# A change to a kernel

A Trainium2 kernel in raw Bass. Each change is traced through the code before it is run; then its result is given, and at the end why.

## The inputs

From the reference program:

~~~python
D_MODEL = 1024
BATCH = 1
SEQ = 256
DEPTH = 2
HEAD_DIM = 64
MIX_WIDTH = D_MODEL
DIFF_WIDTH = MIX_WIDTH // 2
DIFF_HEADS = DIFF_WIDTH // (2 * HEAD_DIM)
SWA_WIDTH = MIX_WIDTH - DIFF_WIDTH
SWA_Q_HEADS = SWA_WIDTH // HEAD_DIM
SWA_KV_HEADS = 2
SWA_GROUP = SWA_Q_HEADS // SWA_KV_HEADS
WINDOW = 128
BLOCK = 128
D_FF = ((8 * D_MODEL // 3 + 127) // 128) * 128
ROPE_THETA = 10000.0
ALPHA = (2.0 * DEPTH) ** 0.25
BETA = (8.0 * DEPTH) ** -0.25
LN_EPS = 1e-5
RMS_EPS = 1e-5
DQ = DIFF_HEADS * 2 * HEAD_DIM
DK = DIFF_HEADS * 2 * HEAD_DIM
DV = DIFF_HEADS * 2 * HEAD_DIM
SQ = SWA_Q_HEADS * HEAD_DIM
SK = SWA_KV_HEADS * HEAD_DIM
SV = SWA_KV_HEADS * HEAD_DIM
IN_COLS = DQ + DK + DV + SQ + SK + SV
CHUNK = 64
D_A = D_MODEL // 2
S5_H = 16
S5_G = D_A // S5_H
S5_P = 64
DT_MIN = 1e-3
DT_MAX = 1e-1
D_B = D_MODEL - D_A
POOL_WINDOWS = (2, 4, 8, 16)
POOL_GROUPS = len(POOL_WINDOWS)
POOL_C = D_B // POOL_GROUPS
SB_HEADS = 16
SB_HEAD_DIM = D_MODEL // SB_HEADS
TOP_K = 2
def setup_inputs(seed=0):
    out = dict(first_inputs(seed))
    for name, value in second_inputs(seed + 1).items():
        if name != "x":
            out[name + "_2"] = value
    return out
def setup_inputs(seed=0):
    import zlib
    import numpy as np
    out = dict(_drawn_inputs(seed))
    spreads = {}
    factors = {'swa_sink': 8.0,
     's5_lambda_re_2': 8.0,
     's5_b_im_2': 2.894,
     's5_c_re_2': 2.69,
     's5_c_im_2': 3.368,
     'ln_ffn_g_2': 3.963}
    for name, (base, spread) in spreads.items():
        noise = np.random.default_rng([zlib.crc32(name.encode()), seed]).standard_normal(out[name].shape)
        drawn = base * np.exp(spread * noise) if base else spread * noise
        out[name] = jnp.asarray(drawn.astype(out[name].dtype))
    for name, factor in factors.items():
        out[name] = (out[name] * factor).astype(out[name].dtype)
    return out
~~~

## The kernel

This version passes the check below. Parts that the changes do not touch are left out, as marked.

~~~python
import math
from contextlib import ExitStack, contextmanager
import numpy as np
import concourse.bass as bass
from concourse import mybir
ALU = mybir.AluOpType
ACT = mybir.ActivationFunctionType
F32 = mybir.dt.float32
F32R = mybir.dt.float32r
I32 = mybir.dt.int32
AX_X = mybir.AxisListType.X
P = 128
T = 256
# ... lines 14 to 16 left out
DEPTH = 2
# ... lines 18 to 25 left out
HD = 64
SCALE = HD ** -0.5
# ... lines 28 to 31 left out
N_EXPERTS = 16
# ... lines 33 to 54 left out
SLOTS = 64
# ... lines 56 to 66 left out
class Tally:
    def __init__(self, engine):
        self.engine, self.n, self.term = engine, {}, {}
    def __call__(self, sem, k=1):
# ... lines 71 to 75 left out
    def loop(self, rounds, per_round):
        start = {id(s): self.n.get(id(s), 0) for s, _ in per_round}
        before = dict(self.n)
# ... lines 79 to 84 left out
        for key, n in self.n.items():
            assert key in start or n == before.get(key), "a semaphore waited for, but not named"
        self.term = {}
def program(nc, a, out):
    with ExitStack() as ctx:
# ... lines 90 to 93 left out
        def sem(name):
            return ctx.enter_context(nc.semaphore(name))
# ... lines 96 to 105 left out
        ident = sb("ident", [P, P])
# ... lines 107 to 113 left out
        causal = sb("causal", [P, T])
# ... lines 115 to 120 left out
        before = sb("before", [P, N_EXPERTS, N_EXPERTS])
        half_pi = sb("half_pi", [P, 1])
        position = sb("position", [P, TT], I32)
        work = nc.alloc_sbuf_tensor_at("work", [P, 14336], F32, offset=WORK_AT)
# ... lines 125 to 130 left out
        h_bank = [bank(f"h{t}") for t in range(TT)]
# ... lines 132 to 153 left out
        tile_taken = sem("tile_taken")
        dve_link = sem("dve_link")
# ... lines 156 to 166 left out
        scores_ready = sem("scores_ready")
        neg_ready = sem("neg_ready")
        exp_ready = sem("exp_ready")
        prob_ready = sem("prob_ready")
        prob_turned = sem("prob_turned")
        pt_ready = sem("pt_ready")
        pv_done = sem("pv_done")
        swa_out = sem("swa_out")
        squares = sem("squares")
# ... lines 176 to 184 stand in the diff
        s5_dve = sem("s5_dve")
        wide_ready = sem("wide_ready")
        wide_turned = sem("wide_turned")
        wide_copied = sem("wide_copied")
        turns_ready = sem("turns_ready")
# ... lines 190 to 270 left out
        def carve(tensor, at, *dims):
            n = int(np.prod(dims))
            v = tensor[:, at:at + n]
            if len(dims) == 1:
                return v
            names = "abcd"[:len(dims)]
            return v.rearrange(f"p ({' '.join(names)}) -> p {' '.join(names)}",
                               **{k: d for k, d in zip(names[1:], dims[1:])})
# ... lines 279 to 284 left out
        rot = carve(work, 10496, 2, 512)
        e1 = carve(work, 11520, 2, 2, T)
        p1 = carve(work, 12544, 2, 2, T)
        pt1 = carve(work, 2048, 2, 512)
        mix = carve(work, 0, TT, D)
        qz2 = carve(work, 0, 8, 2, T)
# ... lines 291 to 301 stand in the diff
        c_t = carve(work, 5120, 2, 4, P)
        trig = [carve(work, at, 2, 4, T) for at in (6144, 2048)]
        pool_mat = carve(work, 12288, 4, TT, T)
        th = carve(work, 8192, 2, 4, T)
        m5 = carve(work, 10240, 2, 2, T)
        s5 = carve(work, 11264, 2, 2, T)
# ... lines 308 to 364 left out
        def _(pool):
            seen = Tally(pool)
            def link(ins):
                ins.then_inc(pool_link, 1)
                pool.wait_ge(pool_link, seen(pool_link))
            def load(dst, src, to=const_loaded):
                pool.dma_start(dst, src, allow_slow_non_contiguous=True).then_inc(to, 16)
# ... lines 372 to 377 left out
            pool.memset(ident[:, :], 0.0).then_inc(pool_link, 1)
            pool.wait_ge(pool_link, seen(pool_link))
            pool.affine_select(out=ident[:, :], in_=ident[:, :], compare_op=ALU.not_equal, fill=1.0, base=0,
# ... lines 381 to 389 left out
            pool.memset(causal[:, :], 0.0).then_inc(pool_link, 1)
            pool.memset(before[:, :, :], 1.0).then_inc(pool_link, 1)
# ... lines 392 to 396 left out
            pool.affine_select(out=causal[:, P:T], in_=causal[:, P:T], compare_op=ALU.is_gt, fill=FAR, base=0,
                               pattern=[[-1, P]], channel_multiplier=1).then_inc(const_made, 1)
            pool.affine_select(out=before[:, :, :], in_=before[:, :, :], compare_op=ALU.is_gt, fill=0.0, base=0,
                               pattern=[[1, N_EXPERTS], [-1, N_EXPERTS]], channel_multiplier=0).then_inc(const_made, 1)
            pool.memset(qz1, 0.0).then_inc(zeroed, 1)
            def split_low(first):
                for n in range(first, first + 4):
                    pool.wait_ge(hi_ready, n + 1)
                    pool.wait_ge(lo_ready, n)
                    pool.tensor_tensor(lo[n % RAW][:, :], raw[n % RAW][:, :], hi[n % RAW][:, :].bitcast(F32), ALU.subtract)\
# ... lines 407 to 459 left out
            pool.memset(qz2, 0.0).then_inc(zeroed, 1)
# ... lines 461 to 471 left out
        def _(pe):
# ... lines 473 to 556 left out
            def half_down(w, t, c, first, last):
                for k in range(2):
                    left = ht_hi[:, k, t * P:(t + 1) * P], ht_lo[:, k, t * P:(t + 1) * P]
# ... lines 560 to 571 left out
            def gated(ready):
# ... lines 573 to 576 left out
                first_tile(h_bank, half=first_half, second=lambda: turn_x(1, ready=ready))
# ... lines 578 to 585 left out
                for u in range(2):
                    gate_up.append(unit(4))
                    mm = four(h_bank[0][:, :], gate_up[u], u, 0)
                mm.then_inc(first_half, 1)
                before = unit(2)
                pe.wait_ge(ht_lo_ready, seen(ht_lo_ready))
                for c in range(2):
                    half_down(before, 0, c, False, False)
                turn_half(0, turn_bank[0])
                half_down(before, 1, 0, False, False)
# ... lines 596 to 599 left out
                for u in range(2):
                    four(h_bank[1][:, :], gate_up[u], u, 1).then_inc(unit_used, 1)
                half_down(before, 1, 1, False, False).then_inc(unit_used, 1)
                turn_half(1, h_bank[0])
# ... lines 604 to 607 left out
            def turn_rows(get, pairs, b0=0):
                for r in range(pairs):
# ... lines 610 to 612 left out
                    for m in range(2):
                        for t in range(TT):
                            mm = pe.transpose(turn_bank[b][:, m * T + t * P:m * T + (t + 1) * P], get(2 * r + m, t),
                                              ident[:, :])
# ... lines 617 to 626 left out
            def hybrid(l):
# ... lines 628 to 640 left out
                def scores(i):
# ... lines 642 to 645 left out
                    for c in range(2):
                        mm = pe.matmul(h_bank[i % 2][:, c * T:(c + 1) * T], qz1[:, i // 2, c, t * P:(t + 1) * P],
                                       kt1[:, k_tile, :], start=True, stop=True)
                    mm.then_inc(scores_ready, 1)
                def turn(i):
                    pe.wait_ge(prob_ready, seen(prob_ready))
                    for c in range(1 if i < 8 else 2):
                        for kt_ in range(2):
                            mm = pe.transpose(turn_bank[i % 2][:, c * T + kt_ * P:c * T + (kt_ + 1) * P],
                                              p1[:, i % 2, c, kt_ * P:(kt_ + 1) * P], ident[:, :])
                    mm.then_inc(prob_turned, 1)
                def pv(i):
                    pe.wait_ge(pt_ready, seen(pt_ready))
                    t = i % 2
                    for c in range(1 if i < 8 else 2):
                        if i < 8:
                            dst = y_bank[t][0][:, (i // 2) * P:(i // 2 + 1) * P]
                            cols = slice((i // 2) * P, (i // 2 + 1) * P)
                        else:
                            head = 2 * ((i - 8) // 2) + c
                            dst = y_bank[t][1][:, head * HD:(head + 1) * HD]
                            kv = head // (SWA_Q // 2)
                            cols = slice(512 + kv * HD, 512 + (kv + 1) * HD)
                        for kt_ in range(2):
                            mm = pe.matmul(dst, pt1[:, i % 2, c * T + kt_ * P:c * T + (kt_ + 1) * P], v1[:, kt_, cols],
# ... lines 671 to 676 left out
            def stick_breaking():
                for j in range(6):
                    (first_tile if j == 0 else tile)([y_bank[t][j % 2] for t in range(TT)])
                    if 1 <= j <= 4:
                        pe.wait_ge(row_ready, seen(row_ready, TT))
                        turn_rows(lambda m, t: qk_row[:, (j - 1) % 2, t, m * P:(m + 1) * P], 2)
                pe.wait_ge(tile_taken, seen(tile_taken, 2 * TT))
                banks = [y_bank[t][c] for t in range(TT) for c in range(2)]
# ... lines 685 to 694 stand in the diff
                    for c in range(2):
                        for k in range(i % 2 + 1):
                            mm = pe.transpose(turn_bank[i % 2][:, c * T + k * P:c * T + (k + 1) * P],
                                              w2[:, i % 2, c, k * P:(k + 1) * P], ident[:, :])
                    mm.then_inc(prob_turned, 1)
                def pv(i):
                    pe.wait_ge(pt_ready, seen(pt_ready))
                    pair, t = i // 2, i % 2
                    for c in range(2):
                        head = 2 * pair + c
                        at = (pair % 2) * T + t * P
                        for k in range(t + 1):
                            mm = pe.matmul(banks[pair // 2][HD * c:HD * c + HD, at:at + P],
                                           v2[:, k, head * HD:(head + 1) * HD],
# ... lines 709 to 715 stand in the diff
                first_tile([y_bank[t][0] for t in range(TT)])
                pe.wait_ge(wide_ready, 4)
                for r in range(4):
                    src = (bb_wide, c_wide)[r // 2]
                    if r >= 2:
                        pe.wait_ge(wide_copied, seen(wide_copied))
                    for c in range(4):
# ... lines 723 to 726 left out
                        mm = pe.transpose(turn_bank[r % 2][:, c * P:(c + 1) * P], block, ident[:, :])
# ... lines 728 to 740 left out
                def inputs(i):
# ... lines 742 to 744 left out
                    for ri in range(2):
                        mm = pe.matmul(h_bank[i % 2][:, ri * T:(ri + 1) * T], bb_t[32 * q:32 * q + 32, ri, c, :],
                                       ab_t[32 * q:32 * q + 32, c, :], start=True, stop=True)
                    mm.then_inc(bu_ready, 1)
                def outputs(i):
# ... lines 750 to 753 left out
                    for at, (left, right) in enumerate(terms):
                        mm = pe.matmul(y_bank[c // 2][c % 2][32 * q:32 * q + 32, 0:T],
                                       left[:, c, 32 * q:32 * q + 32], right, start=at == 0, stop=at == 3)
# ... lines 757 to 770 left out
                for m in range(4):
                    for k in range(4):
                        mm = mm3(pe, h_bank[m // 2][:, (m % 2) * T:(m % 2 + 1) * T],
# ... lines 774 to 779 left out
            def before_experts():
                def route(t):
                    pe.wait_ge(xt_lo_ready, seen(xt_lo_ready, 2))
                    for k in range(KD):
                        mm = mm3(pe, h_bank[t][:, 0:N_EXPERTS], xt_part(k, t), (rw_hi[:, k, :], rw_lo[:, k, :]),
# ... lines 785 to 801 left out
                for at, left, t, start, stop in products:
                    mm = pe.matmul(h_bank[0][:, at * N_EXPERTS:(at + 1) * N_EXPERTS], left, chosen[:, t], start=start,
# ... lines 804 to 808 left out
            def experts(l):
                pe.wait_ge(overflow_known, l + 1)
                pe.wait_ge(tile_taken, seen(tile_taken, TT))
                before = dict(seen.n)
                with pe.If(pe.value_load(overflow[0:1, 0:1], min_val=0, max_val=1) == 0):
                    gathered_experts(l)
                after, seen.n = seen.n, dict(before)
                with pe.Else():
                    whole_experts(l)
                for s in moe_loaded:
                    assert seen.n.get(id(s)) == after.get(id(s))
# ... lines 820 to 823 left out
            def gathered_experts(l):
# ... lines 825 to 853 left out
                def down_expert(e):
                    b = e % 2
                    pe.wait_ge(turned_ready[l], seen(turned_ready[l]))
                    for u in range(2):
                        w = moe_unit(l, e, 4 + u, 2)
                        for k in range(2):
                            left = turned[:, b, k * P + u * SLOTS:k * P + (u + 1) * SLOTS]
# ... lines 861 to 907 left out
            def whole_experts(l):
# ... lines 909 to 949 left out
                pe.transpose(turn_bank[0][:, 0:P], ident[:, :], ident[:, :]).then_inc(moe_out, 1)
# ... lines 951 to 964 left out
        def _(act):
            seen = Tally(act)
            n = [0]
            def link(ins):
                ins.then_inc(act_link, 1)
                act.wait_ge(act_link, seen(act_link))
# ... lines 971 to 984 left out
            def gated(aside=()):
                def silu(t):
                    act.activation(gate_act[:, t], h_bank[t][:, 0:HALF], ACT.Silu).then_inc(gate_ready, 1)
# ... lines 988 to 1032 left out
                high_half(1, h_bank[0])
# ... lines 1034 to 1042 left out
            def turned_rows(dsts):
                for r, dst in enumerate(dsts):
                    act.wait_ge(row_turned, seen(row_turned))
                    src = turn_bank[r % 2][:, :].rearrange("p (m t) -> p m t", m=2)
                    if len(dst.shape) == 3:
                        ins = act.activation(dst, src, ACT.Copy)
                    else:
                        for c in range(2):
                            rows = slice(HD * c, HD * c + HD)
                            ins = act.activation(dst[rows, :, c], src[rows], ACT.Copy)
                    ins.then_inc(col_ready, 1)
            def make_lambda():
# ... lines 1055 to 1057 left out
                act.activation(lam_e, lam_e, ACT.Exp).then_inc(lam_exps, 1)
            def make_rope():
                act.wait_ge(angles, seen(angles))
                act.activation(rope[:, 1], rope[:, 0], ACT.Sin).then_inc(act_link, 1)
                link(act.activation(rot[:, 0, 0:TT * HD].rearrange("p (t d) -> p t d", t=TT), rope[:, 0], ACT.Abs))
                act.wait_ge(act_link, seen(act_link))
                act.activation(rope[:, 0], rot[:, 0, 0:TT * HD].rearrange("p (t d) -> p t d", t=TT), ACT.Sin,
                               bias=half_pi[:, 0:1], scale=-1.0).then_inc(sines, 1)
            def hybrid(l):
# ... lines 1067 to 1070 left out
                def exps(i):
                    b = i % 2
                    act.wait_ge(neg_ready, seen(neg_ready))
                    for c in range(2):
                        src = h_bank[b][:, c * T:(c + 1) * T] if i < 8 else e1[:, b, c]
                        ins = act.activation(e1[:, b, c], src, ACT.Exp, bias=neg[:, b, c:c + 1], scale=SCALE,
                                             accum_out=sums[:, b, c:c + 1])
                    if i >= 8:
                        ins = act.activation(sink_e[:, b], sink_e[:, b], ACT.Exp)
# ... lines 1080 to 1106 left out
            def stick_breaking():
                high_xt(1)
                for j in range(6):
                    split_to(2 * j + 4)
                    if 1 <= j <= 4:
                        dst = (qz2, kt2)[(j - 1) // 2]
                        k = 4 * ((j - 1) % 2)
# ... lines 1114 to 1130 stand in the diff
                        at = slice(c * T, c * T + (i % 2 + 1) * P)
# ... lines 1132 to 1142 stand in the diff
                for b in range(4):
                    act.activation(xt_hi[:, 2 * b:2 * b + 2, :],
                                   y_bank[b // 2][b % 2][:, :].rearrange("p (k t) -> p k t", k=2), ACT.Copy)\
                        .then_inc(xt_hi_ready, 1)
                split_to(STICK_UNITS + 2)
                high_xt(0)
                split_to(STICK_UNITS + 3)
                stage_done(STICK_UNITS)
            def s5_parameters():
                act.activation(rw_hi[:, :, :], router_w, ACT.Copy).then_inc(rw_hi_ready, 1)
                act.activation(dt5, log_dt, ACT.Exp).then_inc(s5_act, 1)
                act.wait_ge(s5_dve, seen(s5_dve))
                act.activation(mag5, tmpa, ACT.Exp).then_inc(s5_act, 1)
                act.wait_ge(s5_dve, seen(s5_dve))
                act.activation(sin5, r5, ACT.Sin).then_inc(s5_act, 1)
                link(act.activation(abs5, r5, ACT.Abs))
                act.activation(cos5, abs5, ACT.Sin, bias=half_pi[:, 0:1], scale=-1.0).then_inc(s5_act, 1)
            def s5_and_pool():
                high_xt(1)
                split_to(4)
                for r in range(4):
                    act.wait_ge(wide_turned, seen(wide_turned))
                    dst = (bb_t, c_t)[r // 2][:, r % 2]
                    if r == 2:
                        act.activation(minus_c, turn_bank[0][:, :].rearrange("p (c m) -> p c m", c=4), ACT.Copy, scale=-1.0)
                    act.activation(dst, turn_bank[r % 2][:, :].rearrange("p (c m) -> p c m", c=4), ACT.Copy,
                                   scale=-1.0 if r == 3 else 1.0).then_inc(wide_copied, 1)
                def sines_of(c):
# ... lines 1171 to 1173 left out
                    act.activation(trig[c % 2][:, 1], th[:, 0], ACT.Sin, scale=6.283185).then_inc(act_link, 1)
                    link(act.activation(th[:, 1], th[:, 0], ACT.Abs))
                    act.wait_ge(act_link, seen(act_link))
                    act.activation(trig[c % 2][:, 0], th[:, 1], ACT.Sin, bias=half_pi[:, 0:1], scale=-6.283185)\
# ... lines 1178 to 1187 left out
                for g in range(4):
                    ins = act.activation(xt_hi[:, 4 + g, :], turn_bank[g // 2][:, (g % 2) * T:(g % 2 + 1) * T], ACT.Copy,
                                         scale=pool_scale[:, g:g + 1])
# ... lines 1191 to 1195 left out
                def rest(c):
                    act.wait_ge(s5_dve, seen(s5_dve))
                    act.activation(g1, g1, ACT.Sigmoid, scale=GELU_C).then_inc(s5_act, 1)
# ... lines 1199 to 1207 left out
                for b in range(2):
# ... lines 1209 to 1212 left out
                    act.activation(g5[:, 2 * b:2 * b + 2, :], h_bank[b][:, :].rearrange("p (m t) -> p m t", m=2),
                                   ACT.Sigmoid).then_inc(s5_act, 1)
# ... lines 1215 to 1220 left out
            def before_experts(l):
                def scores(t):
                    act.wait_ge(routed, seen(routed))
                    act.activation(r_s[:, t], h_bank[t][:, 0:N_EXPERTS], ACT.Sigmoid).then_inc(route_sig, 1)
# ... lines 1225 to 1229 left out
                for j in range(2):
                    wait_units(2 * j + 2)
                    for t in range(TT):
                        act.activation(ple_gate[:, t, j * 512:(j + 1) * 512], y_bank[t][j][:, :], ACT.Sigmoid)\
                            .then_inc(ple_sig, 1)
                act.preload_act_table(ACT.Silu)
# ... lines 1236 to 1239 left out
            def experts(l):
                act.wait_ge(overflow_known, l + 1)
                before = dict(seen.n)
                with act.If(act.value_load(overflow[0:1, 0:1], min_val=0, max_val=1) == 0):
                    gathered_experts(l)
                seen.n = dict(before)
# ... lines 1246 to 1253 left out
            def gathered_experts(l):
# ... lines 1255 to 1258 left out
                def expert(b, p, next_=True):
                    act.wait_ge(gate_done[l], seen(gate_done[l]))
                    act.activation(silu[:, b], h_bank[0][:, 0:HALF], ACT.Silu).then_inc(silu_ready[l], 1)
# ... lines 1262 to 1264 left out
                    act.activation(turned[:, b, :], h_bank[0][:, :], ACT.Copy).then_inc(turned_ready[l], 1)
# ... lines 1266 to 1275 left out
            def whole_experts(l):
                with seen.loop(N_EXPERTS, [(gate_done[l], 1), (he_turned[l], 1)]):
                    act.wait_ge(gate_done[l], seen(gate_done[l]))
                    for t, src in enumerate((h_bank[0], turn_bank[1])):
# ... lines 1280 to 1282 left out
                    for g in range(2):
                        ins = act.activation(turned_all[:, 2 * g:2 * g + 2, :],
                                             h_bank[g][:, :].rearrange("p (k t) -> p k t", k=2), ACT.Copy)
                    ins.then_inc(turned_ready[l], 1)
            split(2)
            high_xt(0)
            for l in range(DEPTH):
                gated(aside=(make_lambda, make_rope) if l == 0 else ())
                act.preload_act_table(ACT.Exp)
                hybrid(l)
                act.preload_act_table(ACT.Silu)
# ... lines 1294 to 1304 stand in the diff
            seen = Tally(dve)
            n = [0]
            def link(ins):
                ins.then_inc(dve_link, 1)
                dve.wait_ge(dve_link, seen(dve_link))
            base = [0]
            def split(times=1):
                for _ in range(times):
                    r = n[0] % RAW
                    dve.wait_ge(hi_ready, seen(hi_ready))
                    dve.tensor_tensor(lo[r][:, :], raw[r][:, :], hi[r][:, :].bitcast(F32), ALU.subtract)\
# ... lines 1316 to 1325 left out
            def low_h():
                dve.wait_ge(ht_hi_ready, seen(ht_hi_ready))
                dve.tensor_tensor(ht_lo[:, :, :].rearrange("p k t -> p (k t)"), turn_bank[0][:, :],
                                  ht_hi[:, :, :].bitcast(F32).rearrange("p k t -> p (k t)"), ALU.subtract)\
                    .then_inc(ht_lo_ready, 1)
            def low_half(t, bank_):
                dve.wait_ge(ht_hi_ready, seen(ht_hi_ready))
                at = (slice(None), slice(None), slice(t * P, (t + 1) * P))
                dve.tensor_tensor(ht_lo[at], bank_[:, 0:2 * P].rearrange("p (k c) -> p k c", k=2), ht_hi[at].bitcast(F32),
                                  ALU.subtract).then_inc(ht_lo_ready, 1)
            def gated(k, aside=()):
                def product(t):
                    dve.wait_ge(gate_ready, seen(gate_ready))
                    dve.tensor_tensor(h[:, t], h_bank[t][:, HALF:2 * HALF], gate_act[:, t], ALU.mult).then_inc(h_ready, 1)
# ... lines 1340 to 1370 left out
                low_half(1, h_bank[0])
# ... lines 1372 to 1380 left out
            def norm_tile(t, k, coef, done, waits):
                for c in range(2):
                    waits[c]()
                    v = x[:, t, c * 512:(c + 1) * 512]
                    dve.scalar_tensor_tensor(out=v, in0=v, scalar=coef, in1=y_bank[t][c][:, :],
                                             op0=ALU.mult, op1=ALU.add).then_inc(dve_link, 1)
                    dve.wait_ge(dve_link, seen(dve_link, 1 + c))
                    dve.bn_stats(stats[:, t, c, :], x[:, t, c * 512:(c + 1) * 512]).then_inc(dve_link, 1)
                dve.wait_ge(dve_link, seen(dve_link))
# ... lines 1390 to 1392 left out
                link(dve.scalar_tensor_tensor(out=x[:, t, :], in0=x[:, t, :], scalar=moments[:, t, 0:1],
                                              in1=ln_gb[:, 0, :], op0=ALU.subtract, op1=ALU.mult))
                dve.wait_ge(rstd_ready, seen(rstd_ready))
                for c in range(2):
                    v = x[:, t, c * 512:(c + 1) * 512]
                    dve.scalar_tensor_tensor(out=v, in0=v, scalar=rstd[:, t, 0:1], in1=ln_gb[:, 1, c * 512:(c + 1) * 512],
                                             op0=ALU.mult, op1=ALU.add).then_inc(done, 1)
            def low_xt(t):
                for b in range(2):
                    dve.wait_ge(xt_hi_ready, seen(xt_hi_ready))
                    at = (slice(None), slice(4 * b, 4 * b + 4), slice(t * P, (t + 1) * P))
                    dve.tensor_tensor(xt_lo[at], turn_bank[b][:, :].rearrange("p (k t) -> p k t", k=4),
                                      xt_hi[at].bitcast(F32), ALU.subtract).then_inc(xt_lo_ready, 1)
            def reduce_angle(dst, src, whole):
                link(dve.tensor_scalar(whole, src, 1.0 / TWO_PI, ROUND, ALU.mult, ALU.add))
                link(dve.tensor_scalar(whole, whole, ROUND, None, ALU.subtract))
                for part, first in ((TP_HI, src), (TP_MID, dst), (TP_LO, dst)):
                    link(dve.scalar_tensor_tensor(out=dst, in0=whole, scalar=-part, in1=first, op0=ALU.mult, op1=ALU.add))
                return dve.tensor_scalar(dst, dst, PI_IN, -PI_IN, ALU.min, ALU.max)
            def make_lambda():
# ... lines 1413 to 1417 left out
                dve.tensor_reduce(lam_e, prod, AX_X, ALU.add).then_inc(lam_sums, 1)
# ... lines 1419 to 1437 left out
            def rotate(t, src, heads, dsts, done):
                cos = rope[:, 0, t:t + 1, :].broadcast_to([P, heads, HD])
                sin = rope[:, 1, t:t + 1, :].broadcast_to([P, heads, HD])
                by_cos = rot[:, 0, 0:heads * HD].rearrange("p (h d) -> p h d", h=heads)
                by_sin = rot[:, 1, 0:heads * HD].rearrange("p (h d) -> p h d", h=heads)
                dve.tensor_tensor(by_sin[:, :, 0:32], src[:, :, 32:64], sin[:, :, 0:32], ALU.mult).then_inc(dve_link, 1)
                dve.tensor_tensor(by_sin[:, :, 32:64], src[:, :, 0:32], sin[:, :, 32:64], ALU.mult).then_inc(dve_link, 1)
                dve.tensor_tensor(by_cos, src, cos, ALU.mult).then_inc(tile_taken, 1)
                dve.wait_ge(dve_link, seen(dve_link, 2))
                dve.wait_ge(tile_taken, seen(tile_taken))
                for dst in dsts:
                    ins = dve.tensor_tensor(dst, by_cos, by_sin, ALU.add)
                ins.then_inc(done, 1)
                if done is dve_link:
                    dve.wait_ge(dve_link, seen(dve_link))
            def hybrid(l):
                low_xt(1)
                for j in range(5):
                    split_to((4, 6, 7, 9, 9)[j])
                    wait_units((2, 4, 6, 7, 9)[j])
                    for t in range(TT):
                        bank_ = y_bank[t][j % 2]
                        if j < 3:
                            rotate(t, bank_[:, :].rearrange("p (h d) -> p h d", h=8), 8,
                                   [qk[:, t, j * 512:(j + 1) * 512].rearrange("p (h d) -> p h d", h=8)], dve_link)
# ... lines 1463 to 1470 left out
                def maxima(i):
                    b = i % 2
                    dve.wait_ge(scores_ready, seen(scores_ready))
                    if i >= 2:
                        dve.wait_ge(prob_ready, 16 * l + i - 1)
                    s = h_bank[b][:, :].rearrange("p (c k) -> p c k", c=2)
                    if i >= 8:
                        pair, t = (i - 8) // 2, i % 2
                        mask = swa_mask[:, t:t + 1, :].broadcast_to([P, 2, T])
                        link(dve.tensor_tensor(e1[:, b], s, mask, ALU.add))
                        s = e1[:, b]
                    link(dve.tensor_reduce(nmax[:, b], s, AX_X, ALU.max, negate=True))
                    if i < 8:
                        dve.tensor_scalar(neg[:, b], nmax[:, b], SCALE, None, ALU.mult).then_inc(neg_ready, 1)
                    else:
                        two = slice(2 * pair, 2 * pair + 2)
                        link(dve.scalar_tensor_tensor(out=neg[:, b], in0=nmax[:, b], scalar=SCALE,
                                                      in1=neg_sink[:, l, two], op0=ALU.mult, op1=ALU.min))
                        dve.tensor_tensor(sink_e[:, b], sink[:, l, two], neg[:, b], ALU.add).then_inc(neg_ready, 1)
                def probs(i):
# ... lines 1491 to 1494 left out
                    if i < 8:
                        link(dve.reciprocal(inv[:, b], sums[:, b]))
                        link(dve.tensor_scalar(p1[:, b, 1], e1[:, b, 1], inv[:, b, 1:2], lam[:, l:l + 1], ALU.mult, ALU.mult))
                        dve.scalar_tensor_tensor(out=p1[:, b, 0], in0=e1[:, b, 0], scalar=inv[:, b, 0:1], in1=p1[:, b, 1],
                                                 op0=ALU.mult, op1=ALU.subtract).then_inc(prob_ready, 1)
                    else:
                        link(dve.tensor_tensor(sums[:, b], sums[:, b], sink_e[:, b], ALU.add))
# ... lines 1502 to 1525 left out
            def stick_breaking():
                low_xt(1)
                for j in range(6):
                    split_to(min(2 * j + 4, 12))
                    wait_units(2 * j + 2)
                    for t in range(TT):
                        if j < 4:
                            dve.tensor_copy(qk_row[:, j % 2, t], y_bank[t][j % 2][:, :]).then_inc(row_ready, 1)
                        else:
# ... lines 1535 to 1567 stand in the diff
                                      y_bank[b // 2][b % 2][:, :].rearrange("p (k t) -> p k t", k=2),
                                      xt_hi[:, 2 * b:2 * b + 2, :].bitcast(F32), ALU.subtract).then_inc(xt_lo_ready, 1)
                leave_split(4)
                split_to(STICK_UNITS + 2)
                matrix_norm(8, STICK_UNITS)
            def s5_parameters():
                dve.wait_ge(rw_hi_ready, 1)
                dve.tensor_tensor(rw_lo[:, :, :], router_w, rw_hi[:, :, :].bitcast(F32), ALU.subtract)\
# ... lines 1576 to 1584 left out
                link(dve.tensor_tensor(den, den, tmpb, ALU.add))
# ... lines 1586 to 1589 left out
                link(dve.tensor_scalar(lbr, lbr, 1.0, None, ALU.subtract))
                for f, (u, v), op in ((fre, (lam_re, lam_im), ALU.add), (fim, (lam_im, lam_re), ALU.subtract)):
                    link(dve.tensor_tensor(tmpa, lbr, u, ALU.mult))
                    link(dve.tensor_tensor(tmpb, lbi, v, ALU.mult))
                    first, second = (tmpa, tmpb) if op is ALU.add else (tmpb, tmpa)
                    link(dve.tensor_tensor(f, first, second, op))
                    link(dve.tensor_tensor(f, f, den, ALU.mult))
            def s5_matrices():
                dve.wait_ge(s5_loaded, 16 * 6)
                link(dve.memset(bb_wide, 0.0))
                f_re = fre.rearrange("p (i o) -> p i o", o=1).broadcast_to([P, 16, 16])
                f_im = fim.rearrange("p (i o) -> p i o", o=1).broadcast_to([P, 16, 16])
                for ri in range(2):
                    link(dve.tensor_tensor(bb_tmp[:, 0], b_nat[:, ri], f_re, ALU.mult))
                    link(dve.tensor_tensor(bb_tmp[:, 1], b_nat[:, 1 - ri], f_im, ALU.mult))
                    for g in range(2):
                        r = slice(P5 * g, P5 * g + P5)
                        link(dve.tensor_tensor(bb_wide[r, ri, :, 16 * g:16 * g + 16], bb_tmp[r, 0], bb_tmp[r, 1],
                                               ALU.subtract if ri == 0 else ALU.add))
# ... lines 1609 to 1612 left out
            def s5_and_pool():
                def angles_of(c):
                    phi = phi5[:, 4 * c:4 * c + 4].rearrange("p (i o) -> p i o", o=1).broadcast_to([P, 4, T])
                    time = time_row.rearrange("p (o t) -> p o t", o=1).broadcast_to([P, 4, T])
                    link(dve.tensor_tensor(th[:, 0], phi, time, ALU.mult))
                    link(dve.tensor_scalar(th[:, 1], th[:, 0], ROUND, ROUND, ALU.add, ALU.subtract))
                    dve.tensor_tensor(th[:, 0], th[:, 0], th[:, 1], ALU.subtract).then_inc(turns_ready, 1)
# ... lines 1620 to 1628 left out
                def gelu(c, part):
                    if part == 0:
                        dve.wait_ge(y_part, 4 * (c + 1))
                        dve.scalar_tensor_tensor(out=y5[:, c], in0=ab_t[:, c], scalar=d_skip[:, c:c + 1],
                                                 in1=y_bank[c // 2][c % 2][:, 0:T],
                                                 op0=ALU.mult, op1=ALU.add).then_inc(s5_dve, 1)
                    elif part == 1:
                        dve.wait_ge(s5_act, seen(s5_act))
                        link(dve.tensor_scalar(g1, g1, 0.044715, 1.0, ALU.mult, ALU.add))
# ... lines 1638 to 1641 left out
                    else:
                        dve.wait_ge(xt_hi_ready, seen(xt_hi_ready))
                        dve.tensor_tensor(xt_lo[:, c, :], y5[:, c], xt_hi[:, c, :].bitcast(F32), ALU.subtract)\
                            .then_inc(xt_lo_ready, 1)
                for c in range(4):
# ... lines 1647 to 1649 left out
                    if c == 1:
                        dve.wait_ge(xt_hi_ready, seen(xt_hi_ready))
                        for g in range(4):
                            ins = dve.scalar_tensor_tensor(out=xt_lo[:, 4 + g, :],
                                                           in0=turn_bank[g // 2][:, (g % 2) * T:(g % 2 + 1) * T],
                                                           scalar=pool_scale[:, g:g + 1], in1=xt_hi[:, 4 + g, :].bitcast(F32),
                                                           op0=ALU.mult, op1=ALU.subtract)
                        ins.then_inc(xt_lo_ready, 1)
                    for q in range(4):
# ... lines 1659 to 1662 left out
                        bu = h_bank[i % 2][:, :].rearrange("p (c t) -> p c t", c=2)
                        for j in range(2):
                            dve.tensor_tensor(m5[:, j], bu, trig[c % 2][:, j, q:q + 1, :].broadcast_to([P, 2, T]), ALU.mult)\
                                .then_inc(dve_link, 1)
                        dve.wait_ge(dve_link, seen(dve_link, 2))
                        dve.tensor_tensor(m5[:, 0, 0], m5[:, 0, 0], m5[:, 1, 1], ALU.add).then_inc(dve_link, 1)
                        dve.tensor_tensor(m5[:, 0, 1], m5[:, 0, 1], m5[:, 1, 0], ALU.subtract).then_inc(dve_link, 1)
                        dve.wait_ge(dve_link, seen(dve_link, 2))
                        if i >= 2:
                            dve.wait_ge(st_ready, 2 * (i - 1))
                        for ri in range(2):
                            ins = dve.tensor_tensor_scan(s5[:, i % 2, ri], mag5[:, i:i + 1].broadcast_to([P, T]),
# ... lines 1675 to 1693 left out
            def before_experts(l):
# ... lines 1695 to 1698 left out
                dve.tensor_copy(tri.rearrange("p a c -> p (a c)"), tri_ones).then_inc(dve_link, 1)
                dve.wait_ge(dve_link, seen(dve_link))
                dve.wait_ge(route_sig, seen(route_sig, TT))
                bias = router_b.rearrange("p (o e) -> p o e", o=1).broadcast_to([P, TT, N_EXPERTS])
                link(dve.tensor_tensor(r_sel, r_s, bias, ALU.add))
                four = r_sel.rearrange("p t (g e) -> p (t g) e", g=N_GROUPS)
                for i, (u, v, op) in enumerate(((0, 1, ALU.max), (0, 1, ALU.min), (2, 3, ALU.max), (2, 3, ALU.min))):
                    dve.tensor_tensor(r_two[:, i], four[:, :, u], four[:, :, v], op).then_inc(dve_link, 1)
                dve.wait_ge(dve_link, seen(dve_link, 4))
                dve.tensor_tensor(r_two[:, 4], r_two[:, 0], r_two[:, 2], ALU.max).then_inc(dve_link, 1)
                dve.tensor_tensor(r_two[:, 5], r_two[:, 0], r_two[:, 2], ALU.min).then_inc(dve_link, 1)
                dve.tensor_tensor(r_two[:, 6], r_two[:, 1], r_two[:, 3], ALU.max).then_inc(dve_link, 1)
                dve.wait_ge(dve_link, seen(dve_link, 3))
# ... lines 1712 to 1714 left out
                def rank(values, t, n_values, dst):
# ... lines 1716 to 1718 left out
                    dve.tensor_tensor(g, others, mine, ALU.is_gt).then_inc(dve_link, 1)
                    dve.tensor_tensor(q, others, mine, ALU.is_equal).then_inc(dve_link, 1)
                    dve.wait_ge(dve_link, seen(dve_link, 2))
# ... lines 1722 to 1745 left out
                dve.tensor_scalar(slot_of, h_bank[0][:, 0:TT * N_EXPERTS].rearrange("p (t e) -> p t e", t=TT), ELSEWHERE,
                                  None, ALU.add).then_inc(dve_link, 1)
                link(dve.tensor_reduce(most, h_bank[0][:, TT * N_EXPERTS:(TT + 1) * N_EXPERTS], AX_X, ALU.max))
                dve.wait_ge(dve_link, seen(dve_link))
# ... lines 1750 to 1763 left out
            def experts(l):
                dve.wait_ge(overflow_known, l + 1)
                before = dict(seen.n)
# ... lines 1767 to 1780 left out
            def mix_input():
                for t in range(TT):
                    dve.scalar_tensor_tensor(out=x[:, t, :], in0=x[:, t, :], scalar=ALPHA, in1=ple_gate[:, t, :],
                                             op0=ALU.mult, op1=ALU.add).then_inc(x_mixed, 1)
            def column(table, t, e):
                return table[:, t, e:e + 1] if isinstance(e, int) else table[:, t, bass.ds(e, 1)]
            def gathered_experts(l):
# ... lines 1788 to 1793 left out
                def expert(e, b, p, next_=True):
# ... lines 1795 to 1802 left out
                    dve.tensor_tensor(he[:, b], h_bank[1][:, 0:HALF], silu[:, b], ALU.mult).then_inc(he_ready[l], 1)
# ... lines 1804 to 1855 left out
        both = [m[512 * u:512 * u + 512, c:c + HALF].reshape(4, P, HALF) for m, c in ((v, c0), (w, w0))]
        return np.concatenate(both, axis=2).transpose(1, 0, 2).reshape(P, UNIT)
# ... lines 1858 to 1896 left out
def packed_params(a):
# ... lines 1898 to 1902 left out
    scale = a["pool_scale_2"][0].reshape(4, P).T
# ... lines 1904 to 1925 left out
~~~

## The check

Each version is built for the chip and then run in the instruction-level simulator with its race detector on. The run must end, and the outputs must be finite and agree with the reference within bounds. A version can fail by a data race, a semaphore race, a deadlock, NaN or inf, wrong values, a read of memory that it has not written, or a refusal by the build. The simulator fills memory that was never written with NaN and refuses most reads of bytes that still belong to an earlier tile.

## Change 1, to the kernel above

~~~diff
--- before.py
+++ after.py
@@ -176,9 +176,8 @@
         sub_rstd = sem("sub_rstd")
         mix_ready = sem("mix_ready")
         zeroed = sem("zeroed")
-        zm_ready = sem("zm_ready")
-        sp_ready = sem("sp_ready")
-        arg_ready = sem("arg_ready")
+        left_ready = sem("left_ready")
+        taken_ready = sem("taken_ready")
         w_ready = sem("w_ready")
         s5_loaded = sem("s5_loaded")
         s5_act = sem("s5_act")
@@ -291,11 +290,11 @@
         kt2 = carve(work, 4096, 8, T)
         v2 = carve(work, 6144, TT, D)
         qk_row = carve(work, 8192, 2, TT, 512)
-        zm = carve(work, 8192, 2, 2, T)
-        sp_ = carve(work, 9216, 2, 2, T)
-        soft = carve(work, 10240, 2, 2, T)
-        w2 = carve(work, 11264, 2, 2, T)
-        wt2 = carve(work, 12288, 2, 512)
+        taken = carve(work, 8192, 2, 2, T)
+        left = carve(work, 9216, 2, 2, T)
+        after = carve(work, 10240, 2, 2, T + 1)
+        w2 = carve(work, 11268, 2, 2, T)
+        wt2 = carve(work, 12292, 2, 512)
         ab_row = carve(work, 2048, TT, D)
         ab_t = carve(work, 0, 8, T)
         bb_t = carve(work, 4096, 2, 4, P)
@@ -685,10 +684,13 @@
                 def scores(i):
                     t = i % 2
                     if i >= 2:
-                        pe.wait_ge(zm_ready, seen(zm_ready))
+                        pe.wait_ge(taken_ready, seen(taken_ready))
                     for c in range(2):
-                        mm = pe.matmul(h_bank[i % 2][:, c * T:c * T + (t + 1) * P], qz2[:, i // 2, c, t * P:(t + 1) * P],
-                                       kt2[:, i // 2, 0:(t + 1) * P], start=True, stop=True)
+                        for k in range(t + 1):
+                            dst = h_bank[i % 2][:, c * T + k * P:c * T + (k + 1) * P]
+                            mm = pe.matmul(dst, qz2[:, i // 2, c, t * P:(t + 1) * P], kt2[:, i // 2, k * P:(k + 1) * P],
+                                           start=True, stop=k < t)
+                        mm = pe.matmul(dst, ident[:, :], causal[:, P:T], start=False, stop=True)
                     mm.then_inc(scores_ready, 1)
                 def turn(i):
                     pe.wait_ge(w_ready, seen(w_ready))
@@ -709,7 +711,7 @@
                                            wt2[:, i % 2, c * T + k * P:c * T + (k + 1) * P], start=k == 0, stop=k == t)
                     mm.then_inc(pv_done, 1)
                 items(16, 2, scores, turn, pv)
-                pe.wait_ge(zm_ready, seen(zm_ready, 2))
+                pe.wait_ge(taken_ready, seen(taken_ready, 2))
                 pe.wait_ge(xt_lo_ready, seen(xt_lo_ready, 4))
                 matrix()
             def s5_and_pool():
@@ -1114,17 +1116,14 @@
                         if j == 1:
                             act.wait_ge(zeroed, DEPTH + 1)
                         turned_rows([dst[:, k + 2 * r:k + 2 * r + 2] for r in range(2)])
-                def logs(i):
+                def sigmoids(i):
                     b, n_keys = i % 2, (i % 2 + 1) * P
-                    act.wait_ge(zm_ready, seen(zm_ready))
-                    v = sp_[:, b, :, 0:n_keys]
-                    link(act.activation(v, zm[:, b, :, 0:n_keys], ACT.Abs))
-                    link(act.activation(v, v, ACT.Exp, scale=-1.0))
-                    act.activation(v, v, ACT.Ln, bias=1.0).then_inc(sp_ready, 1)
-                def weights(i):
-                    b, n_keys = i % 2, (i % 2 + 1) * P
-                    act.wait_ge(arg_ready, seen(arg_ready))
-                    act.activation(w2[:, b, :, 0:n_keys], zm[:, b, :, 0:n_keys], ACT.Exp).then_inc(w_ready, 1)
+                    act.wait_ge(scores_ready, seen(scores_ready))
+                    if i >= 2:
+                        act.wait_ge(w_ready, i - 1)
+                    s = h_bank[b][:, :].rearrange("p (c k) -> p c k", c=2)[:, :, 0:n_keys]
+                    act.activation(left[:, b, :, 0:n_keys], s, ACT.Sigmoid, scale=-SCALE).then_inc(left_ready, 1)
+                    act.activation(taken[:, b, :, 0:n_keys], s, ACT.Sigmoid, scale=SCALE).then_inc(taken_ready, 1)
                 def copies(i):
                     act.wait_ge(prob_turned, seen(prob_turned))
                     for c in range(2):
@@ -1132,11 +1131,10 @@
                         ins = act.activation(wt2[:, i % 2, at], turn_bank[i % 2][:, at], ACT.Copy)
                     ins.then_inc(pt_ready, 1)
                 split_to(STICK_UNITS)
+                seen(scores_ready, 16 * DEPTH)
                 for i in range(18):
                     if i < 16:
-                        logs(i)
-                    if 1 <= i < 17:
-                        weights(i - 1)
+                        sigmoids(i)
                     if i >= 2:
                         copies(i - 2)
                 act.wait_ge(pv_done, seen(pv_done, 16))
@@ -1294,11 +1292,12 @@
                 gated(aside=(s5_parameters,) if l == DEPTH - 1 else ())
             for l in range(DEPTH):
                 (s5_and_pool, stick_breaking)[l]()
-                act.preload_act_table(ACT.Sigmoid)
+                if l == 0:
+                    act.preload_act_table(ACT.Sigmoid)
                 before_experts(l)
                 experts(l)
                 if l < DEPTH - 1:
-                    act.preload_act_table_set("natural_log_exp_and_others")
+                    act.preload_act_table(ACT.Sigmoid)
                     high_xt(0)
         @block.vector
         def _(dve):
@@ -1535,33 +1534,22 @@
                             dve.tensor_copy(v2[:, t, (j - 4) * 512:(j - 3) * 512], y_bank[t][j % 2][:, :])\
                                 .then_inc(tile_taken, 1)
                 seen(tile_taken, 2 * TT)
-                def masked(i):
+                def weights(i):
                     b, n_keys = i % 2, (i % 2 + 1) * P
-                    if i >= 2:
-                        dve.wait_ge(w_ready, seen(w_ready))
-                    dve.wait_ge(scores_ready, seen(scores_ready))
-                    mask = causal[:, T - n_keys:T].rearrange("p (o k) -> p o k", o=1).broadcast_to([P, 2, n_keys])
-                    s = h_bank[b][:, :].rearrange("p (c k) -> p c k", c=2)[:, :, 0:n_keys]
-                    dve.scalar_tensor_tensor(out=zm[:, b, :, 0:n_keys], in0=s, scalar=SCALE, in1=mask,
-                                             op0=ALU.mult, op1=ALU.add).then_inc(zm_ready, 1)
-                def exponents(i):
-                    b, n_keys = i % 2, (i % 2 + 1) * P
-                    dve.wait_ge(sp_ready, seen(sp_ready))
+                    dve.wait_ge(left_ready, seen(left_ready))
+                    for c in range(2):
+                        dve.tensor_tensor_scan(after[:, b, c, T - n_keys:T][:, ::-1], left[:, b, c, 0:n_keys][:, ::-1],
+                                               before[:, 0, 0:1].broadcast_to([P, n_keys]), 1.0, ALU.mult, ALU.add)\
+                            .then_inc(dve_link, 1)
+                    dve.wait_ge(dve_link, seen(dve_link, 2))
+                    dve.wait_ge(taken_ready, seen(taken_ready))
                     if i >= 2:
                         dve.wait_ge(prob_turned, 16 * DEPTH + i - 1)
-                    z, keep = zm[:, b, :, 0:n_keys], soft[:, b, :, 0:n_keys]
-                    link(dve.scalar_tensor_tensor(out=keep, in0=z, scalar=0.0, in1=sp_[:, b, :, 0:n_keys],
-                                                  op0=ALU.max, op1=ALU.add))
-                    for c in range(2):
-                        dve.tensor_tensor_scan(w2[:, b, c, 0:n_keys][:, ::-1], before[:, 1, 0:1].broadcast_to([P, n_keys]),
-                                               soft[:, b, c, 0:n_keys][:, ::-1], 0.0, ALU.mult, ALU.add).then_inc(dve_link, 1)
-                    dve.wait_ge(dve_link, seen(dve_link, 2))
-                    dve.tensor_tensor(z, z, w2[:, b, :, 0:n_keys], ALU.subtract).then_inc(arg_ready, 1)
-                for i in range(17):
-                    if i < 16:
-                        masked(i)
-                    if i >= 1:
-                        exponents(i - 1)
+                    dve.tensor_tensor(w2[:, b, :, 0:n_keys], taken[:, b, :, 0:n_keys],
+                                      after[:, b, :, T - n_keys + 1:T + 1], ALU.mult).then_inc(w_ready, 1)
+                link(dve.memset(after[:, :, :, T:T + 1], 1.0))
+                for i in range(16):
+                    weights(i)
                 for b in range(4):
                     dve.wait_ge(xt_hi_ready, seen(xt_hi_ready))
                     dve.tensor_tensor(xt_lo[:, 2 * b:2 * b + 2, :],
~~~

### Trace

1. The diff, hunk by hunk.
- Semaphores: `zm_ready`, `sp_ready`, `arg_ready` go; `left_ready`, `taken_ready` come.
- Work tensor: `taken` 8192–9216, `left` 9216–10240, `after` 10240–11268 (2·2·257 = 1028 words), `w2` 11268–12292, `wt2` 12292–13316.
- PE `scores`: waits `taken_ready`; one matmul per key block, then an `ident` × `causal` matmul into `h_bank`.
- PE tail: waits `taken_ready` by 2 more.
- ACT: `sigmoids` replaces `logs` and `weights`; the tally skips `16 * DEPTH` of `scores_ready`.
- ACT tables: preloads change.
- DVE: `weights` runs a product scan into `after`, then multiplies into `w2` and raises `w_ready`.

2. Layout. Does the 4-word shift hit anything live? `wt2` ends at 13316, inside the 14336 words of `work`. Words 13312–13316 belong in the printed carves to `pool_mat` (12288–14336) and `p1` (12544–13568), both of other stages. Carves in lines 308 to 364 are left out. `left` ends at 10240, exactly where `qk_row` (2048 words) ends, so the early DVE memset of `after[..., T]`, words 10496 to 11267, does not touch `qk_row`. Those words held `m5`, `s5` and `rot`. DVE gets there only after taking this stage's projection tiles from PE, well past the S5 consumers.

3. ACT now writes `taken` and `left` over `qk_row`. Can it precede PE's transposes? `act.wait_ge(scores_ready, seen(scores_ready))` comes first, and PE issues `scores` after all `turn_rows`. The value is 16·2 = 32 skipped, then 33 for i = 0. Hybrid gives 16 per layer in two layers, so 33 is the increment of `scores(0)`. For i = 7 it is 40, for i = 15 it is 48. Closed.

4. PSUM accumulation. For t = 0: k = 0, start, `stop=0<0` False; then `ident` × causal with start=False into the same `dst`. For t = 1: k = 0 start and stop; k = 1 start, not stopped, columns 128–255 of that half; then the mask into that `dst`. Does a later start destroy an open sum? The Trainium skill's PSUM page says a `first_mm` clears the bits of the whole bank on the written quadrants, without clearing data. Between the open matmul and its mask matmul no other matmul stands, so bits on `dst` are set when the mask arrives and it adds. The second `c` clears bits only over finished data. Each output stays inside one bank of 512 words.

5. Mask contents. `ident.T @ causal[:, P:T]` returns `causal[:, P:T]`: zero where p − k > 0, FAR otherwise. The old code used `causal[:, T - n_keys:T]`, whose first half is zero for t = 1, so the same strict mask lands on the diagonal block. It is now added before SCALE = 1/8. FAR's value is in left-out lines; `swa_mask`-style masking also adds before SCALE, but its value is not printed either. Any mask constant that vanished under the old exponential by a wide margin still does so at an eighth. A finite FAR times the zeros of `ident` gives zero, so no NaN arises from finite values.

6. Is `causal` visible to PE? Pool writes it at the start with `const_made`; PE's wait for constants is left out. However, the `causal` and `before` selects precede Pool's `memset(qz1)` and much later `memset(qz2)`; ACT waits `zeroed` at `DEPTH + 1` before `turned_rows`, and PE's scores read what those copies produced. GPSIMD's queue is FIFO, but the skill warns its eight cores are not barriered between instructions. The semaphore of the later memset fires when all eight cores have done it, each core having done its share of the selects first. The chain holds.

7. Bank reuse, `h_bank[b]`. `scores(2)` waits `taken_ready` ≥ 1, raised by item 0's second sigmoid; the first sigmoid, also a reader, is ahead on strict-FIFO ACT. `scores(15)` waits 14; the tail waits 16, so `matrix()` starts after both last readers. Balanced with 16 increments. While PE writes bank i%2, ACT reads the other.

8. SBUF reuse of `left`/`taken`. `sigmoids(2)` waits `w_ready` ≥ 1, `sigmoids(15)` waits 14. `weights(i-2)` raises it on the multiply that reads `taken`, after `dve_link` was waited for both scans of `left`. Closed. `after[b]` is rewritten by scan i after `left_ready(i)`, which follows `w_ready` i − 1, so its reader has finished.

9. Scan values. `before[:, 0, 0]`: 0 − 0 > 0 is false, so it is 0.0. The recurrence is `left` × previous + 0, initial 1.0, running backwards. For t = 0, `after[128 + k]` is the product of left over j ≥ k; the multiply reads `after[129 + k]`, the product over j > k, and k = 127 reads `after[256]` = 1.0 from the linked memset. For t = 1 it reads 1..256. b equals t, so widths per slot never change and no unwritten word is read. `sigmoid(z)·∏(1 − sigmoid)` equals the old exp(z − Σ softplus) with the sum inclusive. The first row has taken = 0, left = 1, so its weights are 0.

10. `w2` reuse: `prob_turned` ≥ 32 + i − 1 means `turn(i-2)` is done. PE's `turn(i)` waits `w_ready`, now raised by DVE.

11. A lost ordering? Before, `w_ready(i)` came from ACT after `copies(i-2)`, covering `turn_bank[i%2]`. Now DVE raises it with only `sigmoids(i)` behind it, and `copies(i-2)` comes later on ACT. Does `turn(i)` overwrite an unread bank? The body of `items` is left out. But for the last two items `copies(i)` overwrites `wt2[i%2]` with only `prob_turned(i)` to order it behind that slot's reader, so in the passing version `pv(i-2)`, its reader, must precede `turn(i)` on PE. `pv(i-2)` waits `pt_ready(i-2)`, raised by `copies(i-2)`. That wait closes the bank hazard. For i = 0 and 1, `left_ready` follows ACT's `turned_rows`.

12. Deadlock? ACT's order is sigmoids(i), copies(i−2). sigmoids(i) needs scores(i) and weights(i−2); the latter needs turn(i−4). The old ACT already needed scores(i) before copies(i−2), and even weights(i−1). `scores(i)` itself waits only for sigmoids(i−2). No cycle appears: each new edge points to an earlier item or to an earlier step of the same item.

13. Operands and names. ScalarE may read PSUM in fp32; the scan has one reversed and one broadcast SBUF input, both starting at partition 0. Local `after` and `left` inside other PE functions do not shadow names in these functions. Table preloads alter placement only: the Trainium skill's ScalarE page says the back end puts a load before every activation needing one. Sigmoid stays the wanted set through layer 1's `before_experts`.

14. Weighing. No printed fault remains. The riskiest access is `turn(i)` writing `turn_bank[i%2]` without the old ACT order; it closes on `pe.wait_ge(pt_ready, seen(pt_ready))` in `pv(i-2)`. The residual doubt is FAR's size and the unseen carves. The forecast is a pass.

Verdict before the run: it passes the check (chance of passing: 84 in 100).

### Result

The version passed the check. It also gave the right result on a Trainium2 chip.

## Why change 1 passed

A near version failed with a data race:

~~~text
PsumBankConflict: PSUM bank conflict (core 0): PE WRITE(h0) and the earlier Activation READ(h0) both use PSUM bank 4, partitions 0-31, and nothing orders them: the earlier instruction is Activation instruction #642 and engine PE is only synchronized with Activation instructions through #636.
Prior Instruction I-9535 : ACT Activation out=[dt.float32@work_49_set+8192:[[14336, 128], [256, 2], [1, 128]]] in=[dt.float32@h0_set:[[512, 128], [256, 2], [1, 128]], 0, 0.125, 0] func=ActivationFunctionType.Sigmoid  update:S[taken_ready]++1
[cut]
~~~

From that version to this one:

~~~diff
--- before.py
+++ after.py
@@ -1132,4 +1132,5 @@
                     ins.then_inc(pt_ready, 1)
                 split_to(STICK_UNITS)
+                seen(scores_ready, 16 * DEPTH)
                 for i in range(18):
                     if i < 16:
~~~

The change makes ACT a direct reader of the score banks. `sigmoids(i)` waits `act.wait_ge(scores_ready, seen(scores_ready))`, on a semaphore PE already raises in `hybrid`: 16 increments per layer, 32 in all. The kernel before the change read these scores on DVE, whose `maxima` had already counted those 32. ACT's printed hybrid code waits `neg_ready` instead, so ACT's tally starts at zero.

`seen(scores_ready, 16 * DEPTH)` moves it to 32. The 16 items then wait for 33 to 48, and item 0 waits for this stage's `scores(0)`.

The near version lacks that line, so its waits ask for 1 to 16, which the old increments already meet. ACT reads `h_bank` before PE has written it. The message names that reader: a Sigmoid with scale 0.125, output at word 8192 (`taken`, slot 0), raising `taken_ready`, against PE WRITE(h0), with PE synchronized only through #636. The item is likely 0, since PE's `scores` waits `taken_ready` only from item 2.

The code supplies the counts. The rule on unordered use of one bank by two engines comes from the message and from the PSUM page of the Trainium skill, which gives it per bank and quadrant. The near version on the chip: not run.

The trace in hindsight. The forecast was right. Step 3 decided it: it counted 32 skipped, then 33, 40 and 48 for items 0, 7 and 15, and these recount correctly. Step 14 ranked `turn_bank` as riskiest, while the near run broke at the wait that step 3 had closed. Step 11 rests on the left-out body of `items` and on an inference from the passing kernel. Step 5's claim about FAR at an eighth of its weight was a guess, and step 2 left unseen carves open. The simulator pass settles these for the checker, and the correct chip result shows the values hold there too for the tested run.

To carry over. When a change makes an engine wait for the first time on a semaphore that earlier stages already raised, count those increments and check that the engine's own tally starts past them. A tally left at zero makes every such wait up to the old count pass at once.
